# A change to a kernel

A Trainium2 kernel in raw Bass for eight cores. Each change is traced through the code before it is run; then its result is given, and at the end why.

## The inputs

From the reference program:

~~~python
D_MODEL = 1024
BATCH = 8
SEQ = 2048
DEPTH = 2
HEAD_DIM = 64
SWA_Q_HEADS = 8
SWA_KV_HEADS = 2
SWA_WINDOW = 128
MOBA_HEADS = 8
MOBA_BLOCK = 256
MOBA_TOPK = 3
MOBA_Q_CHUNK = 32
D_FF = 4 * D_MODEL
ROPE_THETA = 10000.0
NORM_EPS = 1e-6
NEG_INF = -1e30
SWA_Q_W = SWA_Q_HEADS * HEAD_DIM
SWA_KV_W = SWA_KV_HEADS * HEAD_DIM
MOBA_W = MOBA_HEADS * HEAD_DIM
IN_SPLITS = [SWA_Q_W, SWA_KV_W, SWA_KV_W, MOBA_W, MOBA_W, MOBA_W, D_MODEL, D_MODEL]
IN_W = int(sum(IN_SPLITS))
IN_OFFSETS = [int(o) for o in np.cumsum(IN_SPLITS)[:-1]]
_gather_bh = jax.vmap(jax.vmap(_take_blocks))
def setup_inputs(seed: int = 0) -> dict:
    key = jax.random.key(seed)
    ks = jax.random.split(key, 20)
    f32 = jnp.float32
    def nrm(k, shape, scale):
        return jax.random.normal(k, shape, f32) * scale
    x = jax.random.normal(ks[0], (BATCH, SEQ, D_MODEL), f32)
    c = jax.random.normal(ks[1], (BATCH, D_MODEL), f32)
    offs = jax.random.randint(ks[2], (BATCH, 1), 0, 1024, dtype=jnp.int32)
    positions = (jnp.arange(SEQ, dtype=jnp.int32)[None, :] + offs).astype(jnp.int32)
    return {
        "x": x,
        "c": c,
        "positions": positions,
        "rms_mix": 1.0 + nrm(ks[3], (DEPTH, D_MODEL), 0.05),
        "rms_mlp": 1.0 + nrm(ks[4], (DEPTH, D_MODEL), 0.05),
        "w_ada": nrm(ks[5], (DEPTH, D_MODEL, 6 * D_MODEL), 0.5 * D_MODEL ** -0.5),
        "b_ada": nrm(ks[6], (DEPTH, 6 * D_MODEL), 0.02),
        "w_in": nrm(ks[7], (DEPTH, D_MODEL, IN_W), D_MODEL ** -0.5),
        "q_norm_swa": 1.0 + nrm(ks[8], (DEPTH, HEAD_DIM), 0.05),
        "k_norm_swa": 1.0 + nrm(ks[9], (DEPTH, HEAD_DIM), 0.05),
        "q_norm_moba": 1.0 + nrm(ks[10], (DEPTH, HEAD_DIM), 0.05),
        "k_norm_moba": 1.0 + nrm(ks[11], (DEPTH, HEAD_DIM), 0.05),
        "swa_sinks": nrm(ks[12], (DEPTH, SWA_Q_HEADS), 0.5),
        "w_o_swa": nrm(ks[13], (DEPTH, SWA_Q_W, D_MODEL), SWA_Q_W ** -0.5),
        "w_o_moba": nrm(ks[14], (DEPTH, MOBA_W, D_MODEL), MOBA_W ** -0.5),
        "w_out": nrm(ks[15], (DEPTH, D_MODEL, D_MODEL), D_MODEL ** -0.5),
        "w_up": nrm(ks[16], (DEPTH, D_MODEL, D_FF), D_MODEL ** -0.5),
        "w_down": nrm(ks[17], (DEPTH, D_FF, D_MODEL), D_FF ** -0.5),
    }
~~~

## The kernel

This version passes the check below. Parts that the changes do not touch are left out, as marked.

~~~python
import numpy as np
from contextlib import ExitStack
import concourse.bass as bass
import concourse.mybir as mybir
from concourse.bass_utils import run_bass_kernel_spmd
F32 = mybir.dt.float32
BF16 = mybir.dt.bfloat16
I32 = mybir.dt.int32
AF = mybir.ActivationFunctionType
ALU = mybir.AluOpType
AX = mybir.AxisListType
D = 1024
SEQ = 2048
NT = 16
NS = 4
DFF = 4096
INW = 4352
EPS = 1e-6
NEG = -1.0e5
SCALE = 0.125
DSIZE = {F32: 4, BF16: 2, I32: 4}
TAB_SLACK = 4.0
ENGS = ['pe', 'act', 'dve', 'pool', 'sp']
class Sched:
    def __init__(self):
        self.ops = []
        self.last_writer = {}
        self.readers = {}
        self.last_dma = {}
        self.vt = 0.0
    def add(self, alts, reads=(), writes=(), dma_key=None, nbytes=0, tab=None):
        idx = len(self.ops)
# ... lines 33 to 59 left out
        self.ops.append(dict(alts=alts, eng=alts[0][0], fn=alts[0][1], dur=alts[0][2], deps=deps,
                             dma_key=dma_key, nbytes=nbytes, signal=False, vt=self.vt, tab=tab, tiles=tiles))
        return idx
    def window(self, first, t0, t1, last=None):
        ops = self.ops[first:last]
        total = sum(o['dur'] for o in ops) or 1.0
        acc = 0.0
        for o in ops:
            o['vt'] = t0 + (t1 - t0) * acc / total
            acc += o['dur']
    def schedule(self):
        ops = self.ops
# ... lines 72 to 88 left out
        def place(tile):
            if tile.line is not None and tile.line[tile.line[0]] is not tile:
                return None, 1e9
            if tile.more and sum(bank_free[b] < 1e8 for p in tile.allow for b in p) < 2:
                return None, 1e9
            best = None
            for p in tile.allow:
                f = max(bank_free[b] for b in p)
                if best is None or f < best[1]:
                    best = (p, f)
            return best
        def avail(i):
            r = ready_t[i]
            for tl in ops[i]['tiles']:
                if tl.banks is None:
                    r = max(r, place(tl)[1])
            return r
        self.switches = 0
        SEM = 0.08
        def landing(q, t, us):
            o = 'pool' if q == 'sp' else 'sp'
            dt = max(0.0, t - clock_b[0])
            a, b = sorted((q, o), key=lambda k: left_b[k])
            both = min(2 * left_b[a], dt)
            left_b[a] -= both / 2
            left_b[b] = max(0.0, left_b[b] - both / 2 - (dt - both))
            clock_b[0] = max(clock_b[0], t)
            left_b[q] += us
            return clock_b[0] + left_b[q] + min(left_b[o], left_b[q])
        def release(i):
            op = ops[i]
            if len(op['alts']) > 1:
                best = None
                for a in op['alts']:
                    c = max(ready_t[i], free[a[0]] + backlog[a[0]]) + a[2]
                    if best is None or c < best[0]:
                        best = (c, a)
                op['eng'], op['fn'], op['dur'] = best[1]
            backlog[op['eng']] += op['dur']
            pend[op['eng']].append((op['vt'], i))
# ... lines 129 to 203 left out
        self.ops = new
        self.last_writer = {k: pos[w] for k, w in self.last_writer.items()}
    def emit(self, nc, stack, final_wait_keys=()):
        ops = self.ops
# ... lines 208 to 214 left out
        def needs_edge(op, d):
            p = ops[d]
            return p['dma_key'] is not None or p['eng'] != op['eng'] or p['eng'] != 'pe'
# ... lines 218 to 230 left out
        sems = {e: stack.enter_context(nc.semaphore('s_' + e)) for e in ENGS if cnt[e] > 0}
        dsems = {k: stack.enter_context(nc.semaphore('d_%s' % k)) for k in dcnt}
# ... lines 233 to 236 left out
        for i, op in enumerate(ops):
# ... lines 238 to 250 left out
            for k, (v, d) in sorted(need.items(), key=lambda x: -x[1][1]):
                if kn.get(k, 0) >= v:
                    continue
                waits.append((k, v))
                for kk, vv in ops[d]['clock'].items():
                    if vv > kn.get(kk, 0):
# ... lines 257 to 261 left out
        block = stack.enter_context(nc.Block())
        def run(engname, eng):
            for i in per_eng[engname]:
                op = ops[i]
                for (kind, name), v in op['waits']:
                    eng.wait_ge(dsems[name] if kind == 'd' else sems[name], v)
                if op['fn'] is None:
                    continue
                ins = op['fn'](eng)
                if op['dma_key'] is not None:
                    ins.then_inc(dsems[op['dma_key']], 16)
                elif op['signal']:
                    ins.then_inc(sems[engname], 1)
        @block.tensor
        def _(e):
            run('pe', e)
        @block.scalar
        def _(e):
            run('act', e)
        @block.vector
        def _(e):
            run('dve', e)
        @block.gpsimd
        def _(e):
            run('pool', e)
        @block.sync
        def _(e):
            run('sp', e)
class Tile:
    gran = 2048
    def __init__(self, arena, allow, more, line):
        self.t = arena.t
        self.allow = allow
        self.more = more
        self.line = line
        if line is not None:
            line.append(self)
        self.banks = None
        self.left = 0
        self.end = 0.0
        self.name = self
    @property
    def base(self):
        return 0 if self.banks is None else self.banks[0] * 2048
    def view(self, shape, dt=F32, bank=0):
        return View(self, bank * 2048, tuple(shape), dt)
class Arena:
    base = 0
    def __init__(self, name, tensor, gran):
        self.name = name
        self.gran = gran
        self.t = {}
        for dt in (F32, BF16, I32):
            self.t[dt] = tensor if dt == tensor.dtype else tensor.bitcast(dt)
    def view(self, off, shape, dt):
        return View(self, off, tuple(shape), dt)
class View:
    def __init__(self, arena, off, shape, dt, p0=0, p1=128, idx=None, bc=None):
        self.arena, self.off, self.shape, self.dt = arena, off, shape, dt
        self.p0, self.p1 = p0, p1
        self.idx = idx if idx is not None else tuple(slice(0, n) for n in shape)
        self.bc = bc
    def __getitem__(self, key):
# ... lines 325 to 327 left out
        p0, p1 = self.p0, self.p1
        if isinstance(pk, slice) and pk != slice(None):
            p0, p1 = self.p0 + (pk.start or 0), self.p0 + pk.stop
        rest = list(key[1:])
        new = []
        ri = 0
        for cur in self.idx:
            if isinstance(cur, int):
                new.append(cur)
                continue
            if ri < len(rest):
                r = rest[ri]
                ri += 1
                if isinstance(r, int):
                    new.append(cur.start + r)
                else:
                    a = cur.start + (r.start or 0)
                    b = cur.start + (r.stop if r.stop is not None else cur.stop - cur.start)
                    new.append(slice(a, b))
            else:
                new.append(cur)
        return View(self.arena, self.off, self.shape, self.dt, p0, p1, tuple(new))
    def part(self, p0, p1):
        return View(self.arena, self.off, self.shape, self.dt, self.p0 + p0, self.p0 + p1, self.idx)
    @property
    def ap(self):
        esz = DSIZE[self.dt]
        n = int(np.prod(self.shape))
        e0 = (self.arena.base + self.off) // esz
        base = self.arena.t[self.dt][self.p0:self.p1, e0:e0 + n]
        if len(self.shape) > 1:
            names = ' '.join('d%d' % i for i in range(len(self.shape)))
            kw = {'d%d' % i: self.shape[i] for i in range(1, len(self.shape))}
            base = base.rearrange('p (%s) -> p %s' % (names, names), **kw)
        return base[(slice(None),) + tuple(self.idx)]
    @property
    def keys(self):
        esz = DSIZE[self.dt]
        strides = []
        s = esz
        for nn in reversed(self.shape):
            strides.append(s)
            s *= nn
        strides = strides[::-1]
        lo = self.off
        hi = self.off
        for i, cur in enumerate(self.idx):
            if isinstance(cur, int):
                lo += cur * strides[i]
                hi += cur * strides[i]
            else:
                lo += cur.start * strides[i]
                hi += (cur.stop - 1) * strides[i]
        hi += esz
        g = self.arena.gran
        halves = []
        if self.p0 < 64:
            halves.append(0)
        if self.p1 > 64:
            halves.append(1)
        return [(self.arena.name, gi, h) for gi in range(lo // g, (hi - 1) // g + 1) for h in halves]
class Raw:
    def __init__(self, ap, keys=()):
        self.ap = ap
        self.keys = list(keys)
TABS = {AF.Ln: 'ln', AF.Tanh: 'tanh', AF.Silu: 'silu', AF.Sin: 'sin'}
def _bc(v, where, n):
    a = v.ap
    dims = [list(x) for x in a.ap]
    dims.insert(where, [0, n])
    return Raw(bass.AP(a.tensor, a.offset, dims), v.keys)
def _host_consts():
    cb = np.zeros((128, 768), np.float32)
    cb[:, 0:128] = np.eye(128, dtype=np.float32)
    for m in range(128):
        if m % 64 < 32:
            cb[m + 32, 128 + m] = -1.0
        else:
            cb[m - 32, 128 + m] = 1.0
    cb[0:64, 256:320] = 1.0 / 64
    cb[64:128, 320:384] = 1.0 / 64
    cb[:, 384:512] = 1.0 / 1024
# ... lines 410 to 418 left out
    return cb, cf
XS0 = 0
RW = 65536
KV = 131072
TR = 172032
SB_BYTES = 212736
def build_program(L=2):
    nc = bass.Bass("TRN2", target_bir_lowering=False)
    x_d = nc.dram_tensor("x", [SEQ, D], F32, kind="ExternalInput").ap()
    out_d = nc.dram_tensor("out", [SEQ, D], F32, kind="ExternalOutput").ap()
    pos_d = nc.dram_tensor("pos", [SEQ], I32, kind="ExternalInput").ap()
    cT_d = nc.dram_tensor("cT", [128, 8], F32, kind="ExternalInput").ap()
    vec_d = nc.dram_tensor("vecs", [128, L * 68], F32, kind="ExternalInput").ap()
    sink_d = nc.dram_tensor("sinks", [L, 8], F32, kind="ExternalInput").ap()
    cb_d = nc.dram_tensor("cb", [128, 768], F32, kind="ExternalInput").ap()
    cf_d = nc.dram_tensor("cf", [128, 136], F32, kind="ExternalInput").ap()
    w_ada_d = nc.dram_tensor("w_ada", [L, D, 6 * D], F32, kind="ExternalInput").ap()
    w_in_d = nc.dram_tensor("w_in", [L, D, INW], F32, kind="ExternalInput").ap()
    w_oa_d = nc.dram_tensor("w_o_swa", [L, 512, D], F32, kind="ExternalInput").ap()
    w_ob_d = nc.dram_tensor("w_o_moba", [L, 512, D], F32, kind="ExternalInput").ap()
    w_out_d = nc.dram_tensor("w_out", [L, D, D], F32, kind="ExternalInput").ap()
    w_up_d = nc.dram_tensor("w_up", [L, D, DFF], F32, kind="ExternalInput").ap()
    w_dn_d = nc.dram_tensor("w_down", [L, DFF, D], F32, kind="ExternalInput").ap()
    xsp_d = [[nc.dram_tensor("xsp%d_%d" % (l, s), [128, 8, 512], F32, kind="Internal").ap() for s in range(NS)]
             for l in range(L)]
    cs_d = [nc.dram_tensor("cs%d" % s, [128, 1024], F32, kind="Internal").ap() for s in range(NS)]
    S = Sched()
    with ExitStack() as st:
        sbt = st.enter_context(nc.sbuf_tensor("SB", [128, SB_BYTES // 2], BF16))
        SBA = Arena('SB', sbt, 256)
        SBV = Arena('SBV', sbt, 8)
        PSA = Arena('PS', st.enter_context(nc.psum_tensor("PS", [128, 4096], F32)), 2048)
        def sb(off, shape, dt):
            return (SBV if TR <= off < TR + 6144 else SBA).view(off, shape, dt)
        lines = {}
        def tile(allow=None, more=False, line=None):
            return Tile(PSA, allow or pool_banks[0], more, lines.setdefault(line, [1]) if line else None)
        def ps(shape, dt=F32, allow=None, more=False, line=None):
            return tile(allow, more, line).view(shape, dt)
        def xslot(s):
            return sb(XS0 + s * 16384, (8, 512), F32)
        def ATs(s):
            return sb(XS0 + s * 16384, (8, 512), BF16)
        def hTs(s):
            return sb(XS0 + s * 16384 + 8192, (8, 512), BF16)
        identb = sb(TR, (128,), BF16)
        Rt = sb(TR + 256, (128,), BF16)
# ... lines 466 to 472 left out
        VB = TR + 2304
        def vec(l, off, n):
            return sb(VB + l * 1024 + off, (n,), F32)
        silc = sb(VB + 2048, (8,), BF16)
# ... lines 477 to 483 left out
        T0 = TR + 6144
# ... lines 485 to 503 left out
        csb = [sb(RW + 57344 + i * 4096, (2, 512), F32) for i in range(2)]
# ... lines 505 to 508 left out
        def nxt(name, lst):
            i = rot.get(name, 0)
            rot[name] = i + 1
            return lst[i % len(lst)]
        def fsize(v):
            a = v.ap
            n = 1
            for x in a.ap[1:] if hasattr(a, 'ap') else a.shape[1:]:
                n *= x[1] if hasattr(x, '__len__') else x
            return n
        def mms(items, after=()):
            r, w = list(after), []
            dur = 0.0
# ... lines 522 to 530 left out
            def fn(e, parts=parts):
                ins = None
                for o, l_, rr, a, b in parts:
                    ins = e.matmul(o.ap, l_.ap, rr.ap, start=a, stop=b)
                return ins
            S.add([('pe', fn, dur)], r, w)
        def mm(out, lhsT, rhs, start, stop):
            mms([(out, lhsT, rhs, start, stop)])
        def tr(out, in_, ident):
            S.add([('pe', lambda e, o=out, i=in_, d=ident: e.transpose(o.ap, i.ap, d.ap),
                    0.235 if in_.dt == F32 else 0.1)], list(in_.keys) + list(ident.keys), out.keys)
        def cost(eng, n, two=False, fast=1):
            if eng == 'act':
                return 0.175 + n * 0.000833
            if eng == 'dve':
                return 0.155 + n / 960.0 / fast
            return 0.25 + n * (0.0022 if two else 0.00155)
        def act(out, in_, func, bias=None, scale=1.0):
            r = list(in_.keys)
            kw = {'scale': scale}
            d = cost('act', fsize(in_))
            if bias is not None:
                r += list(bias.keys)
                kw['bias'] = bias.ap
                d += 0.09
            S.add([('act', lambda e, o=out, i=in_: e.activation(out=o.ap, in_=i.ap, func=func, **kw), d)],
                  r, out.keys, tab=TABS.get(func))
        def tt(out, in0, in1, op, engs=('dve',), fast=1):
            def fn(e, o=out, a=in0, b=in1):
                return e.tensor_tensor(out=o.ap, in0=a.ap, in1=b.ap, op=op)
            n = fsize(out)
            S.add([(g, fn, cost(g, n, True, fast)) for g in engs], list(in0.keys) + list(in1.keys), out.keys)
        def ts(out, in0, s1, s2, op0, op1=None, engs=('dve',), fast=1):
            r = list(in0.keys)
            a1, a2 = s1, s2
            if isinstance(s1, (View, Raw)):
                r += list(s1.keys)
                a1 = s1.ap
            if isinstance(s2, (View, Raw)):
                r += list(s2.keys)
                a2 = s2.ap
            def fn(e, o=out, a=in0):
                if op1 is None:
                    return e.tensor_scalar(out=o.ap, in0=a.ap, scalar1=a1, scalar2=None, op0=op0)
                return e.tensor_scalar(out=o.ap, in0=a.ap, scalar1=a1, scalar2=a2, op0=op0, op1=op1)
            S.add([(g, fn, cost(g, fsize(out), False, fast)) for g in engs], r, out.keys)
        def stt(out, in0, sc, in1, op0, op1):
            r = list(in0.keys) + list(in1.keys)
            a = sc
            if isinstance(sc, (View, Raw)):
                r += list(sc.keys)
                a = sc.ap
            S.add([('dve', lambda e, o=out, x=in0, y=in1: e.scalar_tensor_tensor(
                out=o.ap, in0=x.ap, scalar=a, in1=y.ap, op0=op0, op1=op1), cost('dve', fsize(out)) + 0.05)], r, out.keys)
        def cp(out, in_, engs=('dve',), fast=1):
            alts = []
            n = fsize(out)
            for g in engs:
                if g == 'act':
                    alts.append((g, lambda e, o=out, i=in_: e.copy(out=o.ap, in_=i.ap), cost(g, n)))
                else:
                    alts.append((g, lambda e, o=out, i=in_: e.tensor_copy(out=o.ap, in_=i.ap), cost(g, n, False, fast)))
            S.add(alts, in_.keys, out.keys)
        def reduce(out, in_):
            S.add([('dve', lambda e, o=out, i=in_: e.tensor_reduce(out=o.ap, in_=i.ap, axis=AX.X, op=ALU.add),
                    cost('dve', fsize(in_)))], in_.keys, out.keys)
        def memset(out, val, eng='dve'):
            S.add([(eng, lambda e, o=out.ap: e.memset(o, val), cost(eng, fsize(out)))], (), out.keys)
        dmac = {'sp': 0, 'pool': 0}
        def dma(out, in_, eng='sp', key=None, after=()):
            n = 128 * 4 * fsize(out if isinstance(out, View) else in_)
            if key is None:
                dmac[eng] += 1
                key = '%s%d' % (eng, dmac[eng] % 28)
            S.add([(eng, lambda e, o=out.ap, i=in_.ap: e.dma_start(out=o, in_=i), 0.45 if eng == 'sp' else 1.0)],
                  list(in_.keys) + list(after), out.keys, dma_key=key, nbytes=n)
        def wdma(dst, src2d):
            dma(dst, Raw(src2d.rearrange("(kc p) c -> p kc c", p=128)), 'pool')
        ALL = [(b,) for b in range(8)]
        pool_banks = [ALL]
        def at(t):
            S.vt = t
        at(-100.0)
        dma(sb(TR + 1536, (136,), F32), Raw(cf_d), 'sp')
        dma(cin, Raw(cT_d), 'sp')
        for l in range(L):
            dma(vec(l, 0, 68), Raw(vec_d[:, l * 68:(l + 1) * 68]), 'sp')
        dma(esink, Raw(sink_d.rearrange("l h -> (l h)").partition_broadcast(128)), 'sp')
        dma(sb(TR, (768,), BF16), Raw(cb_d), 'pool')
        act(silc, cin, AF.Silu)
        act(esink, esink, AF.Exp)
        for g in range(2):
            cp(esk[g * 64:(g + 1) * 64], SBV.view(esink.off, (L, 2, 4), F32)[g * 64:(g + 1) * 64, :, g])
        memset(kmpad, 0.0)
        def modv(l):
            return vec(l, 272, 48)
        def A1(l):
            return vec(l, 464, 8)
        def A2(l):
            return vec(l, 496, 8)
        def GAIN(l, i):
            return vec(l, 64 + i, 1) if False else sb(VB + l * 1024 + (64 + i) * 4, (1,), F32)
        def ada_group(l, g, wA):
            c0 = g * 2
            dma(wA, Raw(w_ada_d[l, :, c0 * 128:(c0 + 2) * 128].rearrange("(kc p) c -> p kc c", p=128)), 'pool')
            pm = ps((2,), more=True, line='ada')
            for j in range(2):
                for k in range(8):
                    mm(pm[:, j:j + 1], wA[:, k, j * 128:(j + 1) * 128], silc[:, k:k + 1], k == 0, k == 7)
            tt(modv(l)[:, c0:c0 + 2], pm, vec(l, 16, 48) if False else sb(VB + l * 1024 + (16 + c0) * 4, (2,), F32),
               ALU.add)
        def ada_fin(l, part):
            mv = modv(l)
            if part == 0:
                stt(A1(l), mv[:, 8:16], 1.0, sb(VB + l * 1024, (8,), F32), ALU.add, ALU.mult)
            else:
                stt(A2(l), mv[:, 32:40], 1.0, sb(VB + l * 1024 + 32, (8,), F32), ALU.add, ALU.mult)
                ts(mv[:, 16:24], mv[:, 16:24], 0.5, None, ALU.mult)
        def load_w1(l, t):
            at(t)
            w = dict(kb=sb(RW, (8, 512), BF16), vb=sb(RW + 8192, (8, 512), BF16),
                     qa=sb(RW + 16384, (8, 512), BF16), qb=sb(RW + 24576, (8, 512), BF16), kva=wkva)
            wdma(w['kva'], w_in_d[l, :, 512:768])
            wdma(w['kb'], w_in_d[l, :, 1280:1792])
            wdma(w['vb'], w_in_d[l, :, 1792:2304])
            nat = sb(KV + 32768, (8, 512), BF16)
            wdma(nat, w_in_d[l, :, 0:512])
            n5 = sb(KV + 32768, (8, 2, 4, 64), BF16)
            q5 = sb(RW + 16384, (8, 4, 2, 64), BF16)
            for g in range(2):
                cp(q5[:, :, :, g], n5[:, :, g], engs=('dve', 'pool'), fast=4)
            wdma(w['qb'], w_in_d[l, :, 768:1280])
            return w
        adab = [sb(T0 + 18176 + i * 4096, (8, 256), BF16) for i in range(3)]
        xin = [sb(KV + i * 4096, (8, 128), F32) for i in range(8)]
        def load_x(t, after=()):
            xi = xin[t % 8]
            dma(xi, Raw(x_d[t * 128:(t + 1) * 128, :].rearrange("p (a b) -> p a b", b=128)), 'sp', after=after)
            s, tq = t // 4, t % 4
            xs = xslot(s)
            for hb in range(2):
                pv = ps((4, 128))
                for kk in range(4):
                    tr(pv[:, kk], xi[:, hb * 4 + kk], identf)
                cp(xs[:, hb * 4:hb * 4 + 4, tq * 128:(tq + 1) * 128], pv, engs=('act', 'dve'))
        def rope_table(s):
            P0 = KV + 32768
            posi, x = sb(P0, (512,), I32), sb(P0 + 2048, (512,), F32)
            C, Ci = sb(P0 + 4096, (512,), F32), sb(P0 + 6144, (512,), I32)
            cs = csb[s] if s < 2 else sb(XS0 + 3 * 16384 + (s - 2) * 4096, (2, 512), F32)
            B_, A_ = cs[:, 0], cs[:, 1]
            C1 = 6.28125
            C2 = float(2 * np.pi - 6.28125)
            TWO_PI = float(2 * np.pi)
            dma(posi, Raw(pos_d[s * 512:(s + 1) * 512].partition_broadcast(128)), 'sp')
            cp(x, posi)
            ts(x, x, invf, None, ALU.mult)
            ts(C, x, 1.0 / TWO_PI, None, ALU.mult)
            cp(Ci, C)
            cp(C, Ci)
            stt(A_, C, -C1, x, ALU.mult, ALU.add)
            stt(A_, C, -C2, A_, ALU.mult, ALU.add)
            ts(C, A_, float(np.pi), None, ALU.is_gt)
            stt(A_, C, -TWO_PI, A_, ALU.mult, ALU.add)
            ts(B_, A_, float(np.pi / 2), None, ALU.add)
            ts(C, B_, float(np.pi), None, ALU.is_gt)
            stt(B_, C, -TWO_PI, B_, ALU.mult, ALU.add)
            act(A_, A_, AF.Sin)
            act(B_, B_, AF.Sin)
            dma(Raw(cs_d[s], ['cs%d' % s]), cs.arena.view(cs.off, (1024,), F32), 'sp')
        for t in range(4):
            at(-90.0 + t)
            load_x(t)
        at(-95.0)
        for s in range(NS):
            rope_table(s)
        at(-80.0)
        first = [sb(RW + 32768 + i * 4096, (2048,), BF16) for i in range(6)] + [
            sb(T0 + 12288, (2048,), BF16), sb(T0 + 18176, (2048,), BF16)]
        for k in range(8):
            dma(first[k], Raw(w_ada_d[0, k * 128:(k + 1) * 128, 0:2048]), 'pool')
        pm0 = ps((16,))
        for k in range(8):
            for j in range(16):
                mm(pm0[:, j:j + 1], first[k][:, j * 128:(j + 1) * 128], silc[:, k:k + 1], k == 0 and j == 0, k == 7 and j == 15)
        tt(modv(0)[:, 0:16], pm0, sb(VB + 16 * 4, (16,), F32), ALU.add)
        ada_fin(0, 0)
        W1 = load_w1(0, -70.0)
        gates = [first[5].keys, W1['kb'].keys, W1['vb'].keys]
        for t in range(4, NT):
            at(-60.0 + t)
            load_x(t, gates[t // 4 - 1])
        pool_banks[0] = ALL
        def spill(l, s):
            dma(Raw(xsp_d[l][s], ['xsp%d_%d_%d' % (l, s, j) for j in range(8)]), xslot(s), 'sp')
        def norm(s, acol, bcol, dest, order):
            xs = xslot(s)
            nrm_r = nm_r
            pm = ps((512,), more=True, line='norm')
            for n_, k in enumerate(order):
                def f_act(e, o=dest[:, k].ap, i=xs[:, k].ap):
                    return e.activation(out=o, in_=i, func=AF.Square)
                def f_tt(e, o=dest[:, k].ap, i=xs[:, k].ap):
                    return e.tensor_tensor(out=o, in0=i, in1=i, op=ALU.mult)
                S.add([('act', f_act, cost('act', 512)), ('pool', f_tt, cost('pool', 512, True))],
                      xs[:, k].keys, dest[:, k].keys)
            for n_, k in enumerate(order):
                mms([(pm, Oones, dest[:, k], n_ == 0, n_ == 7)], dest.keys if n_ == 0 else ())
            act(nrm_r, pm, AF.Ln, bias=epsc)
            act(nrm_r, nrm_r, AF.Exp, scale=-0.5)
            for k in order:
                t_ = nm_t
                stt(t_, xs[:, k], acol[:, k:k + 1], nrm_r, ALU.mult, ALU.mult)
                o, b = dest[:, k], bcol[:, k:k + 1]
                def f_id(e, o=o.ap, i=t_.ap, b=b.ap):
                    return e.activation(out=o, in_=i, func=AF.Identity, bias=b)
                def f_ts(e, o=o.ap, i=t_.ap, b=b.ap):
                    return e.tensor_scalar(out=o, in0=i, scalar1=b, scalar2=None, op0=ALU.add)
                S.add([('act', f_id, cost('act', 512) + 0.09), ('pool', f_ts, cost('pool', 512))],
                      list(t_.keys) + list(b.keys), o.keys)
        def norm_in_place(s, acol, bcol):
            xs, dest = xslot(s), hTs(s)
            nrm_r = nxt('nr', nrm_rs)
            pm = ps((512,))
            for k in range(8):
                q = nxt('sqt', sqtmp2)
                def f_act(e, o=q.ap, i=xs[:, k].ap):
                    return e.activation(out=o, in_=i, func=AF.Square)
                def f_tt(e, o=q.ap, i=xs[:, k].ap):
                    return e.tensor_tensor(out=o, in0=i, in1=i, op=ALU.mult)
                S.add([('act', f_act, cost('act', 512)), ('pool', f_tt, cost('pool', 512, True))],
                      xs[:, k].keys, q.keys)
                mm(pm, Oones, q, k == 0, k == 7)
            act(nrm_r, pm, AF.Ln, bias=epsc)
            act(nrm_r, nrm_r, AF.Exp, scale=-0.5)
            for k in range(7, -1, -1):
# ... lines 767 to 769 left out
                def f_id(e, o=o.ap, i=t_.ap, b=b.ap):
                    return e.activation(out=o, in_=i, func=AF.Identity, bias=b)
                def f_ts(e, o=o.ap, i=t_.ap, b=b.ap):
                    return e.tensor_scalar(out=o, in0=i, scalar1=b, scalar2=None, op0=ALU.add)
                S.add([('act', f_id, cost('act', 512) + 0.09), ('pool', f_ts, cost('pool', 512))],
                      list(t_.keys) + list(b.keys), o.keys)
        sqtmp2 = [sb(T0 + o, (512,), BF16) for o in (6144, 7168, 12288, 13312)]
        def qk_item(wcols, s, gain, dest, cs):
            h = hTs(s)
            sq_, xn_, r_, t_ = nxt('qk', qkset)
            pin = ps((512,), more=True, line='qk')
            for k in range(8):
                mm(pin, wcols(k), h[:, k], k == 0, k == 7)
            act(sq_, pin, AF.Square)
            pm = ps((512,))
            mm(pm, Bones, sq_, True, True)
            act(r_, pm, AF.Ln, bias=epsc)
            act(r_, r_, AF.Exp, scale=-0.5)
            stt(xn_, pin, gain, r_, ALU.mult, ALU.mult)
            pr = ps((512,))
            mm(pr, Rt, xn_, True, True)
            tt(t_, xn_, cs[:, 0], ALU.mult, engs=('dve', 'pool'))
            tt(r_, pr, cs[:, 1], ALU.mult)
            tt(dest, t_, r_, ALU.add, engs=('dve', 'pool'))
        kept = [2]
        def load_cs(s):
            c = csb[s % 2]
            if kept[0] > 0:
                kept[0] -= 1
                return c
            dma(c.arena.view(c.off, (1024,), F32), Raw(cs_d[s], ['cs%d' % s]), 'sp')
            return c
        def v_block(s, tq, w):
            h = hTs(s)
            c = s * 4 + tq
            tsl = slice(tq * 128, (tq + 1) * 128)
            pva = ps((128,))
            for k in range(8):
                mm(pva, h[:, k, tsl], w['kva'][:, k, 128:256], k == 0, k == 7)
            cp(vst[:, c, 0:128], pva, engs=('act', 'dve'))
            pvb = ps((512,))
            for k in range(8):
                mm(pvb, h[:, k, tsl], w['vb'][:, k], k == 0, k == 7)
            cp(vst[:, c, 128:640], pvb, engs=('act', 'dve'))
        def kv_stage(l, s, w):
            cs = load_cs(s)
            norm_in_place(s, A1(l), modv(l)[:, 0:8])
            sl = slice(s * 512, (s + 1) * 512)
            qk_item(lambda k: w['kva'][:, k, 0:128], s, GAIN(l, 1), kaT[:, sl], cs)
            for p in range(4):
                v_block(s, p, w)
                qk_item(lambda k, p=p: w['kb'][:, k, p * 128:(p + 1) * 128], s, GAIN(l, 3), kbT[:, p, sl], cs)
            for b in range(2 * s, 2 * s + 2):
                if b > 6:
                    continue
                reduce(kmean[:, :, b:b + 1], kbT[:, :, b * 256:(b + 1) * 256])
                for p in range(4):
                    for hf in range(2):
                        h = 2 * p + hf
                        ts(kmpad[hf * 64:(hf + 1) * 64, p, h * 8 + b:h * 8 + b + 1],
                           kmean[hf * 64:(hf + 1) * 64, p, b:b + 1], 1.0 / 256, None, ALU.mult)
        def q_stage(l, s, w):
            cs = load_cs(s)
            A = ATs(s)
            for p in range(4):
                qk_item(lambda k, p=p: w['qa'][:, k, p * 128:(p + 1) * 128], s, GAIN(l, 0), A[:, p], cs)
            for p in range(4):
                qk_item(lambda k, p=p: w['qb'][:, k, p * 128:(p + 1) * 128], s, GAIN(l, 2), A[:, 4 + p], cs)
        def gate_bias(s):
            A = ATs(s)
            bt = biasT[s % 2]
            for tq in range(4):
                qsl = slice(tq * 128, (tq + 1) * 128)
                nb = (s * 4 + tq) // 2
                pgt = tile(SC1, line='sc')
                pg = pgt.view((64,))
                for p in range(4):
                    mm(pg, A[:, 4 + p, qsl], kmpad[:, p], p == 0, p == 3)
                cp(gsb, pgt.view((8, 8)))
                memset(biasq, NEG)
                cmpv = sb(cmpo, (8, nb, nb), F32)
                rkv = SBV.view(rkf.off, (8, nb), F32)
                g_ = gsb[:, :, 0:nb]
                tt(cmpv, _bc(g_, 2, nb), _bc(g_, 3, nb), ALU.is_gt)
                reduce(rkv, cmpv)
                ts(rkv, rkv, -2.0, 0.0, ALU.add, ALU.max)
                for dd in range(2):
                    ts(biasq[:, dd, :, 0:nb], rkv, NEG, None, ALU.mult)
                    memset(biasq[:, dd, :, nb:nb + 1], 0.0)
                pt = ps((128,), BF16, SC1, line='sc')
                tr(pt, SBV.view(biasq.off, (128,), BF16), identb)
                cp(bt[:, qsl], pt)
            return bt
        SC1 = [(0,), (1,), (2,), (3,)]
        SC2 = [(0, 1), (2, 3)]
        def att_stage(l, s):
            A = ATs(s)
# ... lines 867 to 869 left out
            def values(pn, pd, v, p_, q0, first, last):
                for o, w_ in ((pn, v), (pd, lambda hf: ones64)):
                    mms([(o[hf * 64:(hf + 1) * 64, q0:512], w_(hf), p_[:, hf, q0:512], first, last)
                         for hf in range(2)])
            for tq in range(4):
                i = s * 4 + tq
                qsl = slice(tq * 128, (tq + 1) * 128)
                chunks = [i - 1, i] if i > 0 else [i]
                tn, td = tile([(4,)], line='num'), tile([(5,)], line='den')
                pn, pd = tn.view((512,)), td.view((512,))
                for ci, c in enumerate(chunks):
                    ts_ = tile(SC2, line='sc')
                    sc = ts_.view((2, 4, 128))
                    ksl = slice(c * 128, (c + 1) * 128)
                    mms([(sc[:, g], kaT[g * 64:(g + 1) * 64, ksl], A[g * 64:(g + 1) * 64, 0:4, qsl], True, True)
                         for g in range(2)])
                    p_ = nxt('pb', Pb)
                    act(p_, ts_.view((2, 512)), AF.Exp, scale=SCALE)
                    p8 = SBA.view(p_.off, (8, 128), BF16)
                    tt(p8, p8, _bc(mL if c == i else mU, 1, 8), ALU.mult, engs=('dve',), fast=2)
                    values(pn, pd, lambda g, c=c: vst[:, c, g * 64:(g + 1) * 64], p_, 0, ci == 0, ci == len(chunks) - 1)
# ... lines 891 to 925 left out
        def load_c(l, t):
            at(t)
            w = dict(g=[sb(RW + o, (8, 512), BF16) for o in (0, 32768, 8192, 40960)],
                     oa=sb(RW + 16384, (4, 1024), BF16), ob=sb(RW + 24576, (4, 1024), BF16),
                     out=[sb(RW + 49152 + q * 8192, (8, 512), BF16) for q in range(2)])
            for q in (0, 2):
                wdma(w['g'][q], w_in_d[l, :, 2304 + q * 512:2304 + (q + 1) * 512])
            for g in range(2):
                dma(w['oa'][g * 64:(g + 1) * 64],
                    Raw(w_oa_d[l, g * 256:(g + 1) * 256, :].rearrange("(p d) c -> d p c", d=64)), 'pool')
            wdma(w['ob'], w_ob_d[l])
            for q in (1, 3):
                wdma(w['g'][q], w_in_d[l, :, 2304 + q * 512:2304 + (q + 1) * 512])
            for q in range(2):
                wdma(w['out'][q], w_out_d[l, :, q * 512:(q + 1) * 512])
            return w
        def c_mix(s, w, mx):
            A, h = ATs(s), hTs(s)
            for j in range(8):
                q, jc = j // 4, (j % 4) * 128
                for gi, (wo, a0) in enumerate((('oa', 0), ('ob', 4))):
# ... lines 947 to 949 left out
                    act(ctmp[gi], p1, AF.Tanh, scale=0.5)
                    p3 = ps((512,), line='c')
                    for k in range(4):
                        mm(p3, w[wo][:, k, j * 128:(j + 1) * 128], A[:, a0 + k], k == 0, k == 3)
                    stt(ctmp[gi], ctmp[gi], 1.0, p3, ALU.add, ALU.mult)
                tt(mx[:, j], ctmp[0], ctmp[1], ALU.add, engs=('dve', 'pool'))
        def c_out(l, s, w, mx):
            xs = xslot(s)
            for h_ in range(2):
                js = slice(h_ * 4, h_ * 4 + 4)
                dma(xs[:, js], Raw(xsp_d[l][s][:, js], ['xsp%d_%d_%d' % (l, s, j) for j in range(h_ * 4, h_ * 4 + 4)]),
                    'sp')
            for j in range(8):
                q, jc = j // 4, (j % 4) * 128
                p5 = ps((512,), line='c')
                for k in range(8):
                    mm(p5, w['out'][q][:, k, jc:jc + 128], mx[:, k], k == 0, k == 7)
                stt(xs[:, j], p5, modv(l)[:, 16 + j:17 + j], xs[:, j], ALU.mult, ALU.add)
        def load_mlp(l, g, t):
            at(t)
            bo = RW + (g % 2) * 32768
            up = [sb(bo + q * 8192, (8, 512), BF16) for q in range(2)]
            dn = [sb(bo + 16384 + q * 8192, (8, 512), BF16) for q in range(2)]
            for q in range(2):
                wdma(up[q], w_up_d[l, :, g * 1024 + q * 512:g * 1024 + (q + 1) * 512])
            for q in range(2):
                wdma(dn[q], w_dn_d[l, g * 1024:(g + 1) * 1024, q * 512:(q + 1) * 512])
            return up, dn
        def h2(s):
            return sb(KV + s * 8192, (8, 512), BF16)
        def mlp_up(s, up, u):
            for f in range(8):
                pu = ps((512,), line='mlp')
                for k in range(8):
                    mm(pu, up[f // 4][:, k, (f % 4) * 128:(f % 4 + 1) * 128], h2(s)[:, k], k == 0, k == 7)
                sq = nxt('sq', sqs)
                act(sq, pu, AF.Square)
                stt(u[:, f], pu, 0.0, sq, ALU.is_gt, ALU.mult)
        def mlp_down(l, s, dn, u):
            xs = xslot(s)
            for j in range(8):
                pd = ps((512,), line='mlp')
                for f in range(8):
                    mm(pd, dn[j // 4][:, f, (j % 4) * 128:(j % 4 + 1) * 128], u[:, f], f == 0, f == 7)
                stt(xs[:, j], pd, modv(l)[:, 40 + j:41 + j], xs[:, j], ALU.mult, ALU.add)
        ostage = [sb(RW + i * 16384, (4, 8, 128), F32) for i in range(2)]
        adam = [sb(KV + 32768 + i * 4096, (8, 256), BF16) for i in range(2)]
        outkeys = []
        def store_out(s):
            xo = ostage[s % 2]
            xs = xslot(s)
            step = 8 if s < 3 else 2
            for j in range(8):
                pv = ps((4, 128))
                for tq in range(4):
                    tr(pv[:, tq], xs[:, j, tq * 128:(tq + 1) * 128], identf)
                cp(xo[:, :, j], pv, engs=('act', 'dve'))
                if (j + 1) % step == 0:
                    j0 = j + 1 - step
                    key = 'out%d_%d' % (s, j0)
                    for tq in range(4):
                        t = s * 4 + tq
                        outkeys.append('%s_%d' % (key, tq))
                        dma(Raw(out_d[t * 128:(t + 1) * 128, j0 * 128:(j + 1) * 128].rearrange(
                            "p (a b) -> p a b", b=128), ['%s_%d' % (key, tq)]), xo[:, tq, j0:j + 1], 'sp',
                            key='xo%d' % (tq % 4))
        T = 0.0
        for l in range(L):
            if l == 0:
                for s in range(NS):
                    spill(0, s)
            for s in range(NS):
                i0 = len(S.ops)
                kv_stage(l, s, W1)
                S.window(i0, T + s * 17.0, T + s * 17.0 + 20.0)
                if l == 0:
                    i0 = len(S.ops)
                    for g in range(8 + 4 * s, 12 + 4 * s):
                        ada_group(0, g, adab[g % 3])
                    if s == 3:
                        ada_fin(0, 1)
                    S.window(i0, T + s * 17.0, T + s * 17.0 + 17.0)
            for s in range(2):
                i0 = len(S.ops)
                q_stage(l, s, W1)
                S.window(i0, T + 68.0 + 19.0 * s, T + 87.0 + 19.0 * s)
            pool_banks[0] = [(6,), (7,)]
            for s in range(2, NS):
                i0 = len(S.ops)
                q_stage(l, s, W1)
                S.window(i0, T + 40.0 + 33.0 * s, T + 73.0 + 33.0 * s)
            WC = load_c(l, T + 60.0)
            at_t = [(106, 130), (130, 175), (175, 245), (245, 400)]
            c_t = [(230, 290), (290, 345), (345, 400), (400, 428)]
            def c_window(fn, t0, t1, *args):
                i0 = len(S.ops)
                fn(*args)
                S.window(i0, T + t0, T + t1)
            for s in range(NS):
                i0 = len(S.ops)
                att_stage(l, s)
                S.window(i0, T + at_t[s][0], T + at_t[s][1])
                if s > 0:
                    t0, t1 = c_t[s - 1]
                    c_window(c_mix, t0, t0 * 0.3 + t1 * 0.7, s - 1, WC, mixs[0])
                    if s < 3:
                        c_window(c_out, t0 * 0.3 + t1 * 0.7, t1, l, s - 1, WC, mixs[0])
            pool_banks[0] = ALL
            c_window(c_mix, 400, 428, 3, WC, mixs[1])
            c_window(c_out, 428, 442, l, 2, WC, mixs[0])
            c_window(c_out, 442, 456, l, 3, WC, mixs[1])
            T += 456.0
            MW = load_mlp(l, 0, T - 60.0)
            for s in range(NS):
                i0 = len(S.ops)
                norm(s, A2(l), modv(l)[:, 24:32], h2(s), range(8))
                S.window(i0, T - 56.0 + 28.0 * s, T - 36.0 + 28.0 * s)
            un = 0
            for g in range(4):
                if g < 3:
                    MN = load_mlp(l, g + 1, T - 40.0)
                elif l + 1 < L:
                    W1 = load_w1(l + 1, T - 40.0)
                for s in range(NS):
                    i0 = len(S.ops)
                    u = ubuf[un % 2]
                    un += 1
                    mlp_up(s, MW[0], u)
                    S.window(i0, T, T + 14.0)
                    i0 = len(S.ops)
                    mlp_down(l, s, MW[1], u)
                    S.window(i0, T + 14.0, T + 28.0)
                    if l + 1 < L:
                        i0 = len(S.ops)
                        m = g * 4 + s
                        for n_ in range(24 * m // 12, min(24, 24 * (m + 1) // 12)):
                            ada_group(l + 1, n_, adam[n_ % 2])
                            if n_ == 7:
                                ada_fin(l + 1, 0)
                            if n_ == 23:
                                ada_fin(l + 1, 1)
                        S.window(i0, T, T + 28.0)
                    if g == 3:
                        i0 = len(S.ops)
                        if l + 1 < L:
                            spill(l + 1, s)
                        else:
                            store_out(s)
                        S.window(i0, T + 28.0, T + 45.0)
                    T += 28.0
                if g < 3:
                    MW = MN
        S.schedule()
        S.emit(nc, st, final_wait_keys=outkeys)
# ... lines 1104 to 1106 left out
def _prog():
    if 'p' not in _cache:
        _cache['p'] = build_program()
    return _cache['p']
def _in_maps(x, c, positions, rms_mix, rms_mlp, b_ada, q_norm_swa, k_norm_swa, q_norm_moba, k_norm_moba,
             swa_sinks, weights):
    cb, cf = _host_consts()
    L = 2
# ... lines 1115 to 1126 left out
    for b in range(x.shape[0]):
# ... lines 1128 to 1130 left out
        m.update(weights)
        maps.append(m)
    return maps
def kernel(x, c, positions, rms_mix, rms_mlp, w_ada, b_ada, w_in, q_norm_swa, k_norm_swa,
           q_norm_moba, k_norm_moba, swa_sinks, w_o_swa, w_o_moba, w_out, w_up, w_down):
    f = lambda a: np.ascontiguousarray(np.asarray(a, dtype=np.float32))
    x = f(x)
    weights = dict(w_ada=f(w_ada), w_in=f(w_in), w_o_swa=f(w_o_swa), w_o_moba=f(w_o_moba),
                   w_out=f(w_out), w_up=f(w_up), w_down=f(w_down))
    args = (f(c), np.asarray(positions), f(rms_mix), f(rms_mlp), f(b_ada), f(q_norm_swa), f(k_norm_swa),
            f(q_norm_moba), f(k_norm_moba), f(swa_sinks), weights)
    n = x.shape[0]
    maps = _in_maps(x, *args)
    res = run_bass_kernel_spmd(_prog(), maps, core_ids=list(range(n)))
    return np.stack([np.asarray(r["out"], dtype=np.float32) for r in res.results], axis=0)
~~~

## The check

Each version is built for the chip and then run in the instruction-level simulator with its race detector on. The run must end, and the outputs must be finite and agree with the reference within bounds. A version can fail by a data race, a semaphore race, a deadlock, NaN or inf, wrong values, a read of memory that it has not written, or a refusal by the build. The simulator fills memory that was never written with NaN and refuses most reads of bytes that still belong to an earlier tile. The race detector takes semaphore waits and drains, with what follows from them, as order. Queue order serves between TensorE's matmuls and transposes, except in the row-tile case below; on another engine it does not order a compute instruction's write after an earlier compute instruction's read, whatever the distance. It also counts as data races, when nothing orders them, two engines on one PSUM bank and 32-partition quadrant, reads included; two matmuls from different row tiles of one tiling mode into one bank and quadrant; and two Pool instructions in which different Q7 cores both read or both write the same 16 partitions, the cores being counted from each operand's start partition. A wait on an engine's compute instruction covers its earlier compute instructions. Most reads of SBUF or PSUM bytes last written under another tensor's name are refused, padding included.

## Change 1, to the kernel above

~~~diff
--- before.py
+++ after.py
@@ -369,23 +369,24 @@
             strides.append(s)
             s *= nn
         strides = strides[::-1]
-        lo = self.off
-        hi = self.off
-        for i, cur in enumerate(self.idx):
+        starts = [self.off]
+        run = esz
+        for i, cur in reversed(list(enumerate(self.idx))):
             if isinstance(cur, int):
-                lo += cur * strides[i]
-                hi += cur * strides[i]
+                starts = [o + cur * strides[i] for o in starts]
+            elif run == strides[i]:
+                starts = [o + cur.start * strides[i] for o in starts]
+                run = (cur.stop - cur.start) * strides[i]
             else:
-                lo += cur.start * strides[i]
-                hi += (cur.stop - 1) * strides[i]
-        hi += esz
+                starts = [o + j * strides[i] for o in starts for j in range(cur.start, cur.stop)]
         g = self.arena.gran
+        grains = sorted({gi for o in starts for gi in range(o // g, (o + run - 1) // g + 1)})
         halves = []
         if self.p0 < 64:
             halves.append(0)
         if self.p1 > 64:
             halves.append(1)
-        return [(self.arena.name, gi, h) for gi in range(lo // g, (hi - 1) // g + 1) for h in halves]
+        return [(self.arena.name, gi, h) for gi in grains for h in halves]
 class Raw:
     def __init__(self, ap, keys=()):
         self.ap = ap
@@ -653,6 +654,9 @@
             wdma(w['kva'], w_in_d[l, :, 512:768])
             wdma(w['kb'], w_in_d[l, :, 1280:1792])
             wdma(w['vb'], w_in_d[l, :, 1792:2304])
+            return w
+        def load_wq(l, w, t):
+            at(t)
             nat = sb(KV + 32768, (8, 512), BF16)
             wdma(nat, w_in_d[l, :, 0:512])
             n5 = sb(KV + 32768, (8, 2, 4, 64), BF16)
@@ -660,9 +664,8 @@
             for g in range(2):
                 cp(q5[:, :, :, g], n5[:, :, g], engs=('dve', 'pool'), fast=4)
             wdma(w['qb'], w_in_d[l, :, 768:1280])
-            return w
         adab = [sb(T0 + 18176 + i * 4096, (8, 256), BF16) for i in range(3)]
-        xin = [sb(KV + i * 4096, (8, 128), F32) for i in range(8)]
+        xin = [sb((XS0 + 3 * 16384 if i < 4 else RW) + i * 4096, (8, 128), F32) for i in range(8)]
         def load_x(t, after=()):
             xi = xin[t % 8]
             dma(xi, Raw(x_d[t * 128:(t + 1) * 128, :].rearrange("p (a b) -> p a b", b=128)), 'sp', after=after)
@@ -673,17 +676,21 @@
                 for kk in range(4):
                     tr(pv[:, kk], xi[:, hb * 4 + kk], identf)
                 cp(xs[:, hb * 4:hb * 4 + 4, tq * 128:(tq + 1) * 128], pv, engs=('act', 'dve'))
+        posi = sb(XS0 + 2 * 16384, (4, 512), I32)
+        def load_pos(h):
+            n = slice(h * 1024, (h + 1) * 1024)
+            dma(posi[:, 2 * h:2 * h + 2], Raw(pos_d[n].partition_broadcast(128).rearrange("p (a b) -> p a b", b=512)),
+                'sp')
         def rope_table(s):
-            P0 = KV + 32768
-            posi, x = sb(P0, (512,), I32), sb(P0 + 2048, (512,), F32)
-            C, Ci = sb(P0 + 4096, (512,), F32), sb(P0 + 6144, (512,), I32)
-            cs = csb[s] if s < 2 else sb(XS0 + 3 * 16384 + (s - 2) * 4096, (2, 512), F32)
+            P0 = KV + 32768 if s % 2 == 0 else XS0 + 2 * 16384 + 8192
+            x = sb(P0, (512,), F32)
+            C, Ci = sb(P0 + 2048, (512,), F32), sb(P0 + 4096, (512,), I32)
+            cs = csb[s] if s < 2 else sb(T0 + 18176 + (s - 2) * 4096, (2, 512), F32)
             B_, A_ = cs[:, 0], cs[:, 1]
             C1 = 6.28125
             C2 = float(2 * np.pi - 6.28125)
             TWO_PI = float(2 * np.pi)
-            dma(posi, Raw(pos_d[s * 512:(s + 1) * 512].partition_broadcast(128)), 'sp')
-            cp(x, posi)
+            cp(x, posi[:, s])
             ts(x, x, invf, None, ALU.mult)
             ts(C, x, 1.0 / TWO_PI, None, ALU.mult)
             cp(Ci, C)
@@ -697,13 +704,16 @@
             stt(B_, C, -TWO_PI, B_, ALU.mult, ALU.add)
             act(A_, A_, AF.Sin)
             act(B_, B_, AF.Sin)
-            dma(Raw(cs_d[s], ['cs%d' % s]), cs.arena.view(cs.off, (1024,), F32), 'sp')
+            return cs
+        def keep_table(s, cs, after=()):
+            dma(Raw(cs_d[s], ['cs%d' % s]), cs.arena.view(cs.off, (1024,), F32), 'sp', after=after)
+        at(-96.0)
+        load_pos(0)
         for t in range(4):
             at(-90.0 + t)
             load_x(t)
         at(-95.0)
-        for s in range(NS):
-            rope_table(s)
+        tabs = [rope_table(s) for s in range(2)]
         at(-80.0)
         first = [sb(RW + 32768 + i * 4096, (2048,), BF16) for i in range(6)] + [
             sb(T0 + 12288, (2048,), BF16), sb(T0 + 18176, (2048,), BF16)]
@@ -716,11 +726,17 @@
         tt(modv(0)[:, 0:16], pm0, sb(VB + 16 * 4, (16,), F32), ALU.add)
         ada_fin(0, 0)
         W1 = load_w1(0, -70.0)
+        at(3.0)
+        load_pos(1)
+        tabs += [rope_table(s) for s in range(2, 4)]
         gates = [first[5].keys, W1['kb'].keys, W1['vb'].keys]
         for t in range(4, NT):
             at(-60.0 + t)
             load_x(t, gates[t // 4 - 1])
-        pool_banks[0] = ALL
+        load_wq(0, W1, 4.0)
+        at(30.0)
+        for s in range(NS):
+            keep_table(s, tabs[s], xslot(3).keys)
         def spill(l, s):
             dma(Raw(xsp_d[l][s], ['xsp%d_%d_%d' % (l, s, j) for j in range(8)]), xslot(s), 'sp')
         def norm(s, acol, bcol, dest, order):
@@ -791,23 +807,22 @@
             tt(t_, xn_, cs[:, 0], ALU.mult, engs=('dve', 'pool'))
             tt(r_, pr, cs[:, 1], ALU.mult)
             tt(dest, t_, r_, ALU.add, engs=('dve', 'pool'))
-        kept = [2]
+        kept = tabs + tabs[:2]
         def load_cs(s):
             c = csb[s % 2]
-            if kept[0] > 0:
-                kept[0] -= 1
-                return c
+            if kept:
+                return kept.pop(0)
             dma(c.arena.view(c.off, (1024,), F32), Raw(cs_d[s], ['cs%d' % s]), 'sp')
             return c
         def v_block(s, tq, w):
             h = hTs(s)
             c = s * 4 + tq
             tsl = slice(tq * 128, (tq + 1) * 128)
-            pva = ps((128,))
+            pva = ps((128,), more=True, line='v')
             for k in range(8):
                 mm(pva, h[:, k, tsl], w['kva'][:, k, 128:256], k == 0, k == 7)
             cp(vst[:, c, 0:128], pva, engs=('act', 'dve'))
-            pvb = ps((512,))
+            pvb = ps((512,), more=True, line='v')
             for k in range(8):
                 mm(pvb, h[:, k, tsl], w['vb'][:, k], k == 0, k == 7)
             cp(vst[:, c, 128:640], pvb, engs=('act', 'dve'))
@@ -1025,22 +1040,18 @@
                 if l == 0:
                     i0 = len(S.ops)
                     for g in range(8 + 4 * s, 12 + 4 * s):
-                        ada_group(0, g, adab[g % 3])
+                        ada_group(0, g, adab[g % 3 if s == 3 else 2])
                     if s == 3:
                         ada_fin(0, 1)
                     S.window(i0, T + s * 17.0, T + s * 17.0 + 17.0)
-            for s in range(2):
+            for s in range(NS):
                 i0 = len(S.ops)
                 q_stage(l, s, W1)
-                S.window(i0, T + 68.0 + 19.0 * s, T + 87.0 + 19.0 * s)
+                S.window(i0, T + 68.0 + 18.0 * s, T + 86.0 + 18.0 * s)
             pool_banks[0] = [(6,), (7,)]
-            for s in range(2, NS):
-                i0 = len(S.ops)
-                q_stage(l, s, W1)
-                S.window(i0, T + 40.0 + 33.0 * s, T + 73.0 + 33.0 * s)
             WC = load_c(l, T + 60.0)
-            at_t = [(106, 130), (130, 175), (175, 245), (245, 400)]
-            c_t = [(230, 290), (290, 345), (345, 400), (400, 428)]
+            at_t = [(138, 160), (160, 240), (240, 320), (320, 400)]
+            c_t = [(165, 240), (240, 320), (320, 400), (400, 428)]
             def c_window(fn, t0, t1, *args):
                 i0 = len(S.ops)
                 fn(*args)
@@ -1070,6 +1081,7 @@
                     MN = load_mlp(l, g + 1, T - 40.0)
                 elif l + 1 < L:
                     W1 = load_w1(l + 1, T - 40.0)
+                    load_wq(l + 1, W1, T - 40.0)
                 for s in range(NS):
                     i0 = len(S.ops)
                     u = ubuf[un % 2]
~~~

### Trace

1. The diff, in order.
- `View.keys`: the hull `lo..hi` becomes a set of exact runs. It touches every dependency in SBUF and PSUM.
- `load_w1` keeps kva, kb and vb. The new `load_wq` holds `nat` (KV+32768), the q5 copies (RW+16384) and qb (RW+24576).
- `xin`: i=0..3 at 49152+4096i, i=4..7 at RW+4096i.
- `posi`: (4,512) I32 at 32768, filled by two `load_pos` DMAs.
- `rope_table`: scratch at KV+32768 (even s) or 40960 (odd s); tables 2 and 3 at T0+18176 and T0+22272. The store moves to `keep_table`.
- Prologue order: tables 0,1, `first`, `load_w1`, tables 2,3, x tiles 4..15, `load_wq`, `keep_table`.
- `kept` becomes a list of six views.
- `v_block` tiles get `more=True, line='v'`.
- ada groups for s<3 use `adab[2]` only.
- All q stages precede the bank restriction; windows shift.
- Layer 1 calls `load_w1`, then `load_wq`.

2. Can the new `keys` miss a byte? The loop starts with run=esz and goes from the innermost dimension.
- `xs[:, 0:4, 128:256]`, F32 (8,512): inner stride 4 equals run 4, start +512, run 512. The outer stride 2048 differs, so starts are off+512, +2560, +4608, +6656. These are the exact bytes.
- `q5[:, :, :, g]`: run 128, the int adds 128g, stride 256 differs from 128, so 4 then 8 starts. Exact.
- `xs[:, k]`: run 2048, the int adds 2048k. Exact.
- A full inner dimension merges: posi[:, 2:4] has run 2048 equal to its stride, giving start +4096 and run 4096.

When run equals the outer stride, the inner dimensions are whole, or an int took a dimension of size one, so merging is sound. Partial grains round outward through `o // g` and `(o + run - 1) // g`. The emitted access covers the same elements as `ap`, so the old hull had added only bytes that the access itself does not touch.

3. Does a PSUM key lose a bank? Tile has `gran = 2048`, and `sc[:, g]` on (2,4,128) F32 gives start 2048g and run 2048, one bank. `pm[:, j:j+1]` gives start 4j, bank grain 0. Two engines on the same partitions of one tile's bank still share a key.

4. x tiles. t=0..3 go through xin 0..3 (49152..65535, xslot(3)) into slot 0. t=4..7 go through RW+16384..RW+32767 into slot 1. t=8..11 reuse xin 0..3, into slot 2. t=12..15 use xin 4..7, into xslot(3). Does the t=12 copy overwrite xin[0] before t=8 was transposed? The t=8 transposes read those keys earlier in program order, so the copy's write gets a WAR edge to PE. After t=15, `load_wq` writes RW+16384 and RW+24576, whose readers were the transposes of t=12..15; they are registered by then. kb and vb occupy RW..RW+16383, disjoint from xin.

5. posi and scratch. posi spans 32768..40959; odd scratch spans 40960..47103, all in xslot(2). Its next writers are the t=8..11 copies, added after tables 2 and 3. `load_pos(0)` writes rows 0,1 before tables 0,1 read them; `load_pos(1)` writes rows 2,3 before tables 2,3. The source, 1024 ints broadcast to 128 partitions and split (2,512), matches the destination shape. Table 2 reuses KV+32768 after table 0 by key. `nat` comes later and waits for table 2.

6. Tables 2 and 3. T0+18176 is also `first[7]`. The eighth pass of pm0 matmuls reads it, and table 2 is added after, so the write waits. Who writes these bytes before the last read? ada for s=0,1,2 uses `adab[2]`, T0+26368..30463, disjoint. For s=3, g=20..23 gives slots 2,0,1,2, added after `kv_stage(0,3)` read table 3. `sqtmp2` ends at T0+14335. The offsets of qkset, nrm_rs and wkva are in left-out lines; whether they meet T0+18176..26367 cannot be read here.

7. `kept`: [c0,c1,c2,c3,c0,c1]. kv 0..3 pop four and q 0,1 pop c0,c1. q 2 then loads csb[0] from cs_d[2], and q 3 csb[1] from cs_d[3]. Are c0,c1 intact at q 0? csb is RW+57344..65535; `first[0..5]` ends at RW+57343, kv stages 2 and 3 no longer load there, and `load_c` comes later. cs_d[2] is written by `keep_table` with key 'cs2', which the load reads: a DMA-to-DMA edge with a semaphore wait. Layer 1 loads each time, from tensors filled in layer 0.

8. nat against KV. kaT, kbT and vst take 4096+16384+20480 = 40960 bytes, all of KV, so nat lies under some of them. Their writers are in kv_stage, added after `load_wq`, so they wait for the q5 copies, and values stand.

9. Does that wait make a bank cycle? V tiles may hold banks until the q5 copies, which need the transposes of t=12 and t=13, which need a bank. `if tile.more and sum(...) < 2` refuses qk and v tiles the last free bank, so a plain tile can get it. The norm's pm is plain, but its squares and matmuls come after xs[:, 0], and the remaining transposes have lower vt (-48..-45 against 51 and up). The t=8..11 tiles can fill eight banks while their copies wait for tables 2,3. Those tables need only pm0, whose inputs are queued on Pool before kb, the gate of t=8. No cycle appears, though the placing loop in schedule is partly left out.

10. The v line: pva and pvb alternate in creation order, the same order in which windows assign vt. Each is freed by its own `cp`. No tile waits for a later one.

11. Do q stages with all banks meet attention badly? A pin with `more` leaves one bank when placed; attention may then take it. Score pairs are released by Exp, with no need of qk tiles. num and den wait for values and for the steps that read them. c tiles in 6 and 7 end at tanh and stt. Each holder can finish, so pm and pr follow.

12. Legality. `cp(x, posi[:, s])` is a VectorE SBUF copy from I32 to F32 as before. No new Pool operation touches PSUM. The DMAs move equal dtypes on sp. spill now carries vt 30, but the hTs writes still wait for it by key on the upper half of the slot.

13. Weighing. No certain fault was found. The riskiest new access is keeping tables 2 and 3 in adab[0] and adab[1] through four kv stages; `adab[g % 3 if s == 3 else 2]` closes the visible writer, while the left-out temporaries remain a small doubt, with bank cycles behind it. The forecast is that the version passes.

Verdict before the run: it passes the check (chance of passing: 84 in 100).

### Result

The version passed the check. It also gave the right result on a Trainium2 chip.

## Why change 1 passed

A near version produced NaN or inf:

~~~text
NonfiniteError: SB has 37 nan elements, 0.225830078125%
~~~

From that version to this one (the hunks that bear on the fault; 6 others are left out):

~~~diff
--- before.py
+++ after.py
@@ -654,4 +655,7 @@
             wdma(w['kb'], w_in_d[l, :, 1280:1792])
             wdma(w['vb'], w_in_d[l, :, 1792:2304])
+            return w
+        def load_wq(l, w, t):
+            at(t)
             nat = sb(KV + 32768, (8, 512), BF16)
             wdma(nat, w_in_d[l, :, 0:512])
@@ -661,5 +665,4 @@
                 cp(q5[:, :, :, g], n5[:, :, g], engs=('dve', 'pool'), fast=4)
             wdma(w['qb'], w_in_d[l, :, 768:1280])
-            return w
         adab = [sb(T0 + 18176 + i * 4096, (8, 256), BF16) for i in range(3)]
         xin = [sb((XS0 + 3 * 16384 if i < 4 else RW) + i * 4096, (8, 128), F32) for i in range(8)]
@@ -728,11 +727,15 @@
         ada_fin(0, 0)
         W1 = load_w1(0, -70.0)
+        at(3.0)
+        load_pos(1)
+        tabs += [rope_table(s) for s in range(2, 4)]
         gates = [first[5].keys, W1['kb'].keys, W1['vb'].keys]
         for t in range(4, NT):
             at(-60.0 + t)
             load_x(t, gates[t // 4 - 1])
-        at(5.0)
-        for s in (2, 3, 0, 1):
-            keep_table(s, tabs[s], W1['kb'].keys)
+        load_wq(0, W1, 4.0)
+        at(30.0)
+        for s in range(NS):
+            keep_table(s, tabs[s], xslot(3).keys)
         def spill(l, s):
             dma(Raw(xsp_d[l][s], ['xsp%d_%d_%d' % (l, s, j) for j in range(8)]), xslot(s), 'sp')
~~~

The place most easily broken is RW+16384 to RW+32767. `xin[4..7]` now lies there, and so do `qa` (RW+16384) and `qb` (RW+24576). Tiles t=4..7 and t=12..15 are staged in those bytes. `load_wq(0, W1, 4.0)` stands after the `load_x` loop, so the weights are written last; by key, each write waits for the transposes that read the x tiles.

In the near version `load_w1` still wrote `qa` and `qb` before that loop, with `xin` already at the new place. The keys ordered the two writers, but in the wrong sense: x went over the weights, and `q_stage` then used fp32 x read as bf16. The message fits. 37 at 0.225830078125% means 16384 elements, a [128,128] operand such as `w['qa'][:, k, p * 128:(p + 1) * 128]`. Half of its bf16 elements would be low halves of fp32 words. About 1 in 256 of those has an all-ones exponent, so about 32 are expected against 37 reported. The operand is likely, as the message names only SB. The deciding rule comes from the code: dependencies follow program order, so the last writer added supplies the value, and no race is needed for it to be wrong.

The trace in hindsight. The forecast was right. Step 4 decided it: it placed t=12..15 in `xin` 4..7 and had `load_wq` write RW+16384 and RW+24576 after them. Step 9 is false in "Those tables need only pm0": tables 2 and 3 also need `load_pos(1)` through `cp(x, posi[:, s])`, and table 2 needs the scratch at KV+32768 that table 0 used. Its finding of no cycle agrees with the run. Steps 6 and 9 rested partly on left-out lines (the offsets of `qkset`, `nrm_rs` and `wkva`; the placing loop), and step 8 took the KV layout from unprinted definitions. The pass settles those doubts for the checked build. Step 13 ranked the table storage above the reused weight bytes, where the near version failed.

To carry over. When a staging buffer moves onto bytes that also hold weights, list every writer of those bytes in program order and check that the last one before each read is the intended one; key-based ordering prevents the race but keeps a wrong order.
